# A change to a kernel

A Trainium2 kernel in raw Bass. Each change is traced through the code before it is run; then its result is given, and at the end why.

## The inputs

From the reference program:

~~~python
D_MODEL = 1024
BATCH = 1
SEQ = 512
DEPTH = 1
CHUNK = 64
HEAD_DIM = 64
N_HEADS_FOX = 8
N_HEADS_CHUNK = 8
WIDTH_FOX = N_HEADS_FOX * HEAD_DIM
WIDTH_CHUNK = N_HEADS_CHUNK * HEAD_DIM
LEFT_CHUNKS = 8
BAND_CHUNKS = LEFT_CHUNKS + 1
REL_CLIP = 128
Q_BLOCK = 128
D_FF = 2816
CONV_WIDTH = 3
LN_EPS = 1e-5
N_MOD = 6
PROJ_SIZES = (WIDTH_FOX, WIDTH_FOX, WIDTH_FOX, N_HEADS_FOX,
              WIDTH_CHUNK, WIDTH_CHUNK, WIDTH_CHUNK, D_MODEL, D_MODEL)
PROJ_COLS = sum(PROJ_SIZES)
DEPTH_2 = 2
N_MIXERS = 2
N_META = 16
N_HEADS = 16
QK_NOPE_DIM = 64
QK_ROPE_DIM = 32
QK_HEAD_DIM = QK_NOPE_DIM + QK_ROPE_DIM
V_HEAD_DIM = 64
Q_LORA_RANK = 384
KV_LORA_RANK = 256
ROPE_THETA = 10000.0
POOL_WINDOWS = (2, 4, 8, 16)
N_POOL_GROUPS = len(POOL_WINDOWS)
POOL_GROUP_DIM = D_MODEL // N_POOL_GROUPS
NORM_EPS = 1e-6
N_MLA_LAYERS = len(range(0, DEPTH_2, N_MIXERS))
N_POOL_LAYERS = DEPTH_2 - N_MLA_LAYERS
_drawn_inputs = setup_inputs
def setup_inputs(seed=0):
    out = dict(first_inputs(seed))
    for name, value in second_inputs(seed + 1).items():
        if name != "x":
            out[name + "_2"] = value
    return out
def setup_inputs(seed=0):
    import zlib
    import numpy as np
    out = dict(_drawn_inputs(seed))
    spreads = {}
    factors = {'rel_bias': 2.98, 'conv_b': 5.038, 'b_ada': 2.886, 'ffn_conv_b_2': 5.217}
    for name, (base, spread) in spreads.items():
        noise = np.random.default_rng([zlib.crc32(name.encode()), seed]).standard_normal(out[name].shape)
        drawn = base * np.exp(spread * noise) if base else spread * noise
        out[name] = __import__('jax').numpy.asarray(drawn.astype(out[name].dtype))
    for name, factor in factors.items():
        out[name] = (out[name] * factor).astype(out[name].dtype)
    return out
~~~

## The kernel

This version passes the check below. Parts that the changes do not touch are left out, as marked.

~~~python
from contextlib import ExitStack
import concourse.bass as bass
from concourse import mybir
P = 128
D = 1024
KD = D // P
S1 = 512
META = 16
S2 = S1 + META
H1 = 8
H2 = 16
FF = 2816
# ... lines 13 to 66 left out
def tiles_in(name, k, before=None):
# ... lines 68 to 112 left out
def program(nc, xT, meta, stream, ada, vecs, consts, rel, rope, yT):
    with ExitStack() as ctx:
# ... lines 115 to 162 left out
        (_, w_s1, w_s2, w_e, D6_hi, D6_lo, D5_hi, D5_lo, D7_hi, D7_lo, D4_hi, D4_lo) = region(
            ("below_w_s1", KF * S2, F32), ("w_s1", 2 * S2, F32), ("w_s2", 2 * S2, F32), ("w_e", 2 * S2, F32),
            *((f"D{d}_{part}", 4 * QUAD, F32R) for d in (6, 5, 7, 4) for part in ("hi", "lo")))
        (_, w_s1_odd) = region(("below_w_s1_odd", (KF - 4) * S2, F32), ("w_s1_odd", BLK, F32))
        (_, e5) = region(("below_e5", (KF - 1) * S2, F32), ("e5", 2 * QUAD, F32))
        (_, R, D4, D7, D5, D6) = region(
# ... lines 169 to 223 left out
        kh_ok, kl_ok, qh_ok, ql_ok = sem("kh_ok"), sem("kl_ok"), sem("qh_ok"), sem("ql_ok")
        rel_in, rel_ok, rh_ok, rl_ok = sem("rel_in"), sem("rel_ok"), sem("rh_ok"), sem("rl_ok")
        s1_full, nmax1_ok, p1_ok = sem("s1_full"), sem("nmax1_ok"), sem("p1_ok")
        pt1_full, pt1_act, pt1_dve, pv1_done = sem("pt1_full"), sem("pt1_act"), sem("pt1_dve"), sem("pv1_done")
        inv1_ok, on1_ok, ot1_full = sem("inv1_ok"), sem("on1_ok"), sem("ot1_full")
# ... lines 229 to 261 left out
        df_ok, dh_ok, dl_ok, D_0 = on1_ok, qh_ok, ql_ok, STEPS1
# ... lines 263 to 465 left out
            def wait(self, back=0):
                n = self.base + self.k - back
                self.eng.wait_ge(self.s, n if self.g is None else self.g * self.per + n)
# ... lines 469 to 485 left out
        def head_part(name, par, hi):
            t = {("q", 1): q2_hi, ("q", 0): q2_lo, ("k", 1): k2_hi, ("k", 0): k2_lo}[name, hi]
# ... lines 488 to 558 left out
        def o_split1(p, lo):
            o = SHIFT + ((p // FOX1) * 8 + 4 * lo + p % FOX1) * S1
            return O_split[:, o:o + S1]
        block = ctx.enter_context(nc.Block())
        @block.sync
        def _(sp):
            for k in range(KD):
                sp.dma_start(X[:, k * S2 + META:(k + 1) * S2], xT[k]).then_inc(x_in[k], 16)
            def load_w(n, slot, at=None):
                if at is None:
                    at = n if n > BLK0["forget"] else (n + 1) % (BLK0["forget"] + 1)
                sp.wait_ge(w_lo_ok, n + 1)
                sp.dma_start(w_raw[:, slot * BLK:(slot + 1) * BLK],
                             stream[ds(at, 1)].rearrange("a p c -> p (a c)")).then_inc(w_in[slot], 16)
            def load_ada(n, slot):
                if isinstance(n, int) and n < KD:
                    pass
                elif isinstance(n, int) and n < 2 * KD:
                    sp.wait_ge(x_in[slot], 16)
                    sp.dma_start(ada1_w[:, slot * D:(slot + 1) * D],
                                 ada[ds(n, 1)].rearrange("a p c -> p (a c)")).then_inc(x_in[slot], 16)
                    return
                elif isinstance(n, int) and n < 3 * KD:
                    c, k = divmod(n - 2 * KD, KD)
                    if k in ADA_PE:
                        sp.wait_ge(ada_pe, c * len(ADA_PE) + ADA_PE.index(k) + 1)
                    else:
                        sp.wait_ge(ada_used, c * ADA_DVE + k + 1)
                else:
                    sp.wait_ge(ada_used, n + (2 * ADA_DVE - 3 * KD + 1))
                sp.dma_start(ada_w[:, slot * D:(slot + 1) * D],
                             ada[ds(n, 1)].rearrange("a p c -> p (a c)")).then_inc(ada_in[slot], 16)
            load_w(0, 0)
            for n in range(0, 16):
                load_ada(n, n % KD)
            for n in range(1, 5):
                load_w(n, n % 4)
            sp.dma_start(X[:, :].rearrange("p (k t) -> p k t", k=KD)[:, :, 0:META],
                         meta.rearrange("k p t -> p k t")).then_inc(meta_in, 16)
            for n in range(16, 24):
                load_ada(n, n % KD)
                if n in (17, 19, 23):
                    w = {17: 5, 19: 6, 23: 7}[n]
                    load_w(w, w % 4)
            with sp.Fori(0, 2) as g:
                for j in range(4):
                    for i in (2 * j, 2 * j + 1):
                        load_ada(g * 8 + (24 + i), i)
                    load_w(g * 4 + (8 + j), j, g * 4 + (9 + j))
            for j in range(4):
                for i in (2 * j, 2 * j + 1):
                    load_ada(40 + i, i)
                load_w(16 + j, j)
            for n in range(20, 24):
                load_w(n, n % 4)
            n0 = BLK0["merge"] + RING
            for n in range(24, n0):
                load_w(n, n % 4)
            n1 = n0 + -n0 % 4
            for n in range(n0, n1):
                load_w(n, n % 4)
            turns = (WIN0 - n1) // 4
            with sp.Fori(0, turns) as g:
                for j in range(4):
                    load_w(g * 4 + (n1 + j), (n1 + j) % RING, g * 4 + (n1 + j))
            for n in range(n1 + 4 * turns, WIN0):
                load_w(n, n % 4)
            def load_fast(f):
                n = WIN0 + 4 * f
                if f >= 2:
                    sp.wait_ge(fast_lo, W_0 + 3 * (f - 2) + 2)
                elif f:
                    sp.wait_ge(dl_ok, D_0 + 2)
                else:
                    wait_own_room_read(sp)
                sp.dma_start(quad_out(s1_part(f)), quadrants(n, 1, 0)).then_inc(s1_in[f % 2], 16)
                for x, (i, j) in ((0, (0, 0)), (2, (0, 0)), (1, (0, 1)), (3, (1, 1))):
                    sp.wait_ge(w_lo_ok, n + x + 1)
                    if f and x < 2:
                        sp.wait_ge(s2_ok, 2 * (f - 1) + x + 1)
                    sp.dma_start(quad_out(raw_part(x)), quadrants(n, i, j)).then_inc(w_in[(n + x) % RING], 16)
            for f in range(FAST):
                load_fast(f)
            n1 = BLK0["down_a"]
            for x in range(2):
                sp.wait_ge(s2_ok, 2 * (FAST - 1) + x + 1)
                load_w(n1 + x, (n1 + x) % RING)
            n1 += 2
            turns = (NBLK - n1) // 4
            with sp.Fori(0, turns) as g:
                for j in range(4):
                    load_w(g * 4 + (n1 + j), (n1 + j) % RING, g * 4 + (n1 + j))
            for n in range(n1 + 4 * turns, NBLK):
                load_w(n, n % 4)
            for s in range(2):
                a, b = max(META, HALVES[s][0]), HALVES[s][1]
                for k in (0, 1, 5, 2, 3, 6, 4, 7) if s else range(KD):
                    if s and k >= LAST_DVE:
                        sp.wait_ge(pieces_ok, (3, 5, 6)[k - LAST_DVE])
                    else:
                        sp.wait_ge(xh_ok[s], TAIL_N["down_c"] * KD + k + 1)
                    sp.dma_start(yT[k][:, a - META:b - META], X[:, k * S2 + a:k * S2 + b]).then_inc(out_done, 16)
            sp.wait_ge(out_done, 2 * 16 * KD)
        @block.tensor
        def _(pe):
            cnt_ = {"sq": 0, "norm": 0}
            pe.sem_inc(w_used, RING)
            pe.sem_inc(pt_full, 2)
            def spans(T, name=None):
                return [(0, S1, 0)] if T == S1 else [(*half(s, name), COL2) for s in range(2)]
            def mm_part(out, parts, cuts, start):
                for i, (w, x) in enumerate(parts):
                    for a, b, c0 in cuts:
                        pe.matmul(out[:, c0 + a:c0 + b], w, x[:, a:b], start=start and i == 0, stop=False)
            def mm3(out, w_h, w_l, x_h, x_l, cuts, start, stop):
                last = None
                for i, (w, x) in enumerate(((w_l, x_h), (w_h, x_l), (w_h, x_h))):
                    for a, b, c0 in cuts:
                        last = pe.matmul(out[:, c0 + a:c0 + b], w, x[:, a:b], start=start and i == 0,
                                         stop=stop and i == 2)
                return last
            def begin(name, batch, i, g):
                pe.wait_ge(free[(BATCH[name][batch][2] + i) % 4], free_before(name, batch, i, g) + 1)
            def batch(name, bi, g, n, blocks, tiles, kks, cols, x, T, h_ready=None, between=None, place=None,
                      between_at=0, begin_tile=None):
                done = 0
                for bi_, b in enumerate(blocks):
                    slot = (BLK0[name] + b) % RING
                    kk = kks[bi_] if isinstance(kks, tuple) else kks
                    pe.wait_ge(w_lo_ok, n + (b + 1 + RING))
                    for m in range(tiles):
                        if bi_ == 0:
                            if begin_tile is not None:
                                begin_tile(m)
                            else:
                                begin(name, bi, m, g)
                            if place is not None:
                                place(m)
                        for k in range(kk):
                            kt = done + k
                            if m == 0 and h_ready is not None:
                                pe.wait_ge(h_ready[0], h_ready[1] + kt + 1)
# ... lines 701 to 732 left out
            def attention1():
                def scores(n):
# ... lines 735 to 749 left out
                    for par in range(2):
# ... lines 751 to 755 left out
                        else:
                            lo = 0 if i else P
                            for t in (rel_lo, rel_hi):
                                pe.matmul(out[:, (i - 1) * QB + lo:(i + 1) * QB], ident_r[:, :],
                                          rel_part1(t, p, par)[:, lo:256], start=False, stop=False,
# ... lines 761 to 1351 left out
            def moving(p, i):
                if p in (2, 3, 4, 6):
                    hi, lo = {2: (D6_hi, D6_lo), 3: (D5_hi, D5_lo), 4: (D7_hi, D7_lo), 6: (D4_hi, D4_lo)}[p]
                    return hi[:, i * QUAD:(i + 1) * QUAD], lo[:, i * QUAD:(i + 1) * QUAD]
                k, t = {0: (2 * i, 0), 1: (2 * i + 1, 0), 5: (2 * i + 1, 1)}[p]
                return tuple(x[:, t * QUAD:(t + 1) * QUAD] for x in hx1(k))
            def product(f, p):
                q = 7 * f + p
                wait_lo(pe, f, p)
                if f == 0 and p in (2, 3, 4, 6):
                    pe.wait_ge(dl_ok, D_0 + {2: 1, 3: 2, 4: 3, 6: 4}[p])
# ... lines 1363 to 1487 left out
        def _(gp):
            gp.sem_inc(w_lo_ok, RING)
            gp.sem_inc(fin_ok, 2)
            def lower(n, slot):
                gp.wait_ge(w_hi_ok, n + 1)
                o = slice(slot * BLK, (slot + 1) * BLK)
                gp.tensor_tensor(w_lo[:, o], w_raw[:, o], w_hi[:, o].bitcast(F32), ALU.subtract)\
                  .then_inc(w_lo_ok, 1)
            def lower_pieces(name, a=0, b=RING):
                for n in range(BLK0[name] + a, BLK0[name] + b):
                    gp.wait_ge(w_hi_ok, n + 1)
                    for j in range(4):
                        o = slice(n % RING * BLK + j * 256, n % RING * BLK + (j + 1) * 256)
                        ins = gp.tensor_tensor(w_lo[:, o], w_raw[:, o], w_hi[:, o].bitcast(F32), ALU.subtract)
                    ins.then_inc(w_lo_ok, 1)
            def lower_ahead(name):
                hi, lo = own_room[name]
                for n in range(BLK0[name], BLK0[name] + RING):
                    gp.wait_ge(w_hi_ok, n + 1)
                    o = slice(n % RING * BLK, (n % RING + 1) * BLK)
                    gp.tensor_tensor(lo[:, o], w_raw[:, o], hi[:, o].bitcast(F32), ALU.subtract).then_inc(w_lo_ok, 1)
            def lower1(l):
                for k in POOL_LOWERS:
# ... lines 1511 to 1513 left out
                    gp.tensor_tensor(h1(H_lo, k, 0), h1(work, k % 2, 0), h1(H_hi, k, 0).bitcast(F32), ALU.subtract)\
# ... lines 1515 to 1526 left out
            def lower_heads1():
                def split_q(p, i):
# ... lines 1529 to 1534 left out
                    gp.tensor_tensor(q_lo[:, o], q_raw1(p, i), q_hi[:, o].bitcast(F32), ALU.subtract)\
                      .then_inc(ql_ok, 1)
                def split_k(p):
# ... lines 1538 to 1542 left out
                    gp.tensor_tensor(k_part1(k_lo, p), k_raw1(p), k_part1(k_hi, p).bitcast(F32), ALU.subtract)\
                      .then_inc(kl_ok, 1)
                def split_rel(p):
                    gp.wait_ge(rel_ok, 2 * (p - FOX1) + 2)
                    if p >= FOX1 + 2:
                        gp.wait_ge(s1_full, NQ1 * (p - 1))
                    gp.tensor_copy(rel_part1(rel_hi, p), rel_raw[:, :]).then_inc(rh_ok, 1)
                    gp.wait_ge(rh_ok, p - FOX1 + 1)
                    gp.tensor_tensor(rel_part1(rel_lo, p), rel_raw[:, :], rel_part1(rel_hi, p).bitcast(F32),
                                     ALU.subtract).then_inc(rl_ok, 1)
                split_k(0)
                for i in range(NQ1):
                    split_q(0, i)
                lower_blocks(BLK0["merge"], BLK0["merge"] + RING)
                for p in range(1, PAIRS1):
                    split_k(p)
                    split_q(p, 0)
                    if p >= FOX1:
                        split_rel(p)
                    for i in range(1, NQ1):
                        split_q(p, i)
            def lower_doubled(n):
                slot = n % RING
                gp.wait_ge(w_hi_ok, n + 1)
                parts = zip(doubled(w_lo, n, slot), doubled(w_raw, n, slot), doubled(w_hi, n, slot))
                for i, ((lo, _), (_, raw), (hi, _)) in enumerate(parts):
                    ins = gp.tensor_tensor(lo, raw, hi.bitcast(F32), ALU.subtract)
                    if i == 3:
                        ins.then_inc(w_lo_ok, 1)
            def lower_qk2(p, par):
                for j, name in enumerate(("q", "k")):
                    gp.wait_ge(stg_hi, p * 4 + (2 * par + j + 1))
                    if j:
                        gp.wait_ge(stg_lo, p * 4 + (2 * par + 1))
                    gp.tensor_tensor(head_part(name, par, 0), head_raw(name, p, par),
                                     head_part(name, par, 1).bitcast(F32), ALU.subtract).then_inc(stg_lo, 1)
                gp.wait_ge(stg_lo, p * 4 + (2 * par + 2))
            def finish_o2(p, late):
                c = slice(256, S2) if late else slice(0, 256)
                gp.wait_ge(o_ok, part2(p, 1, late) + 2)
                if not late:
                    gp.wait_ge(o_hi, p + 1)
                gp.tensor_tensor(half2[:, c], half2[:, c], twice2[:, c], ALU.mult).then_inc(two_ok, 1)
                gp.wait_ge(two_ok, p * 2 + (late + 1))
                gp.tensor_tensor(O2[:, c], twice2[:, c], half2[:, c], ALU.subtract).then_inc(fin_ok, 1)
            def lower_o2(p):
                gp.wait_ge(o_hi, p + 2)
                gp.tensor_tensor(OQ_lo[:, ds(p * (2 * S2), S2)], O2[:, :],
                                 OK_hi[:, ds(p * S2 + SHIFT, S2)].bitcast(F32), ALU.subtract).then_inc(o_lo, 1)
            lower(0, 0)
            gp.wait_ge(h_ok, 2)
            lower(1, 1)
            gp.wait_ge(h_ok, 4)
            lower_blocks(2, BLK0["merge"])
            lower_heads1()
            lower_blocks(BLK0["merge"] + RING, BLK0["up_a"])
            lower_ahead("up_a")
            lower1(0)
            lower_blocks(BLK0["up_a"] + RING, WIN0)
            def add_sums(f, part):
                if part == 1:
                    if f:
                        gp.wait_ge(s2_ok, 2 * (f - 1) + 1)
                    gp.wait_ge(s1_in[f % 2], S1_0[f % 2] + 16 * (f // 2 + 1))
                    gp.dma_start(quad_out(s1_part(f)), quadrants(WIN0 + 4 * f, 1, 1), accum_op=ALU.add).then_inc(s1_sum, 16)
                else:
                    wait_raw(gp, f, 2)
                    gp.dma_start(quad_out(raw_part(2)), quadrants(WIN0 + 4 * f, 1, 0), accum_op=ALU.add).then_inc(s3_sum, 16)
            def fast_lower(f, p):
                wait_hi(gp, f, p)
# ... lines 1613 to 1622 stand in the diff
                fast_lower(f, 4)
                fast_lower(f, 6)
                if f + 1 < FAST:
                    add_sums(f + 1, 3)
                    fast_lower(f + 1, 0)
                    fast_lower(f + 1, 1)
            lower_blocks(BLK0["down_a"], BLK0["dqkv"])
            lower_ahead("dqkv")
            lower1(1)
            lower_blocks(BLK0["dqkv"] + RING, BLK0["uq"])
            for n in range(BLK0["uq"], BLK0["uk"]):
                lower_doubled(n)
            lower_blocks(BLK0["uk"], BLK0["wo"])
            gp.wait_ge(w_lo_ok, BLK0["wo"] + RING)
            for par, rows in enumerate(TURNED):
                gp.wait_ge(rope_hi, par + 1)
                gp.tensor_tensor(k2_lo[rows, par * S2:(par + 1) * S2], kr[rows, :],
                                 k2_hi[rows, par * S2:(par + 1) * S2].bitcast(F32), ALU.subtract)\
                  .then_inc(rope_lo, 1)
                gp.wait_ge(rope_lo, par + 1)
            lower_blocks(BLK0["wo"], BLK0["wo"] + 2)
            gp.wait_ge(w_lo_ok, BLK0["wo"] + 2 + RING)
            lower_qk2(0, 0)
            lower_qk2(0, 1)
            lower_blocks(BLK0["wo"] + 2, BLK0["wo"] + 4)
            lower_qk2(1, 0)
            lower_qk2(1, 1)
            with gp.Fori(1, H2 // 2 - 1) as p:
                finish_o2(p - 1, 0)
                lower_qk2(p + 1, 0)
                finish_o2(p - 1, 1)
                lower_qk2(p + 1, 1)
                lower_o2(p - 1)
            for p in (H2 // 2 - 2, H2 // 2 - 1):
                finish_o2(p, 0)
                finish_o2(p, 1)
                lower_o2(p)
            def lower_one(name, b):
                lower(BLK0[name] + b, (BLK0[name] + b) % RING)
            def add_x(name, s):
                j = TAIL_N[name]
                for k in range(WEIGH_ADD):
                    gp.wait_ge(wm_ok[s], j * KD + k + 1)
                    x = hf(X, k, s, name)
                    gp.tensor_tensor(x, x, hf(work, k % 2, s, name), ALU.add).then_inc(xh_ok[s], 1)
            lower_blocks(BLK0["wo"] + RING, BLK0["up_b"])
            lower_ahead("up_b")
            add_x("wo", 1)
            lower_blocks(BLK0["up_b"] + RING, BLK0["pool"])
            gp.wait_ge(w_lo_ok, BLK0["pool"] + RING)
            gp.wait_ge(w_hi_ok, BLK0["pool"] + 2)
            gp.sem_inc(w_lo_ok, 2)
            lower_pieces("up_c", 0, 4)
            add_x("pool", 1)
            lower_blocks(BLK0["up_c"] + 4, NBLK)
            def over_root(k):
                m = hf(m_out, k, 1, "down_c")
                gp.tensor_tensor(m, m, hf(RS, 0, 1, "down_c"), ALU.mult).then_inc(pieces_ok, 1)
            def add_last(k, n):
                gp.wait_ge(pieces_ok, n)
                x = hf(X, k, 1, "down_c")
                gp.tensor_tensor(x, x, hf(m_out, k, 1, "down_c"), ALU.add).then_inc(pieces_ok, 1)
            gp.wait_ge(rs2_ok[1], 7)
            over_root(5)
            over_root(6)
            add_last(5, 1)
            over_root(7)
            add_last(6, 2)
            add_last(7, 4)
        @block.scalar
        def _(act_):
# ... lines 1694 to 1834 left out
            def split(n, T, hi, scale=None, shift=None):
                for k in range(n):
# ... lines 1837 to 1843 left out
                    copy(hi(k), ht(work, k % 2, T)).then_inc(t_hi, 1)
# ... lines 1845 to 1882 left out
            def stage_head(p, par, j):
                name = ("q", "k")[j]
                copy(head_part(name, par, 1), head_raw(name, p, par)).then_inc(stg_hi, 1)
            def attention2():
                pairs, U = H2 // 2, 10
                def exps(p, t, first):
                    i, q0, qn, ke, c0 = tile2(t)
                    act_.wait_ge(nmax_ok, p * U + (t + 1))
                    if t >= 5 or not first:
                        act_.wait_ge(pt_full, p * U + (t - 2))
                    act_.activation(p_buf2(t)[0:qn, 0:ke], scores2(t), ACT.Exp,
                                    bias=small[0:qn, t % 2:t % 2 + 1]).then_inc(p_ok, 1)
                def turn_sums(p, par, late, first=False):
                    if not first:
                        act_.wait_ge(o_ok, part2(p, par, late, 2) + 2)
                    act_.wait_ge(pv_done, part2(p, par, late))
                    r = o_part2(inv2, par, late)
                    act_.activation(r, o_psum2(par, late, 1), ACT.Ln).then_inc(ln_ok, 1)
                    act_.wait_ge(ln_ok, part2(p, par, late))
                    act_.activation(r, r, ACT.Exp, scale=-1.0).then_inc(inv_ok, 1)
                def round_o(p):
                    act_.wait_ge(fin_ok, p * 2 + 4)
                    copy(OK_hi[:, ds(p * S2 + SHIFT, S2)], O2[:, :]).then_inc(o_hi, 1)
                def weights(p, t, first):
                    par = t // 5
                    act_.wait_ge(pt_full, p * U + (t + 3))
                    if not first:
                        act_.wait_ge(pv_done, part2(p, par, 0, 2))
                    copy(pt2(par, 0, 0, QB), PS[:, 2, 512 * (t % 2):512 * (t % 2) + QB]).then_inc(pt0_ok, 1)
                def step(p, t, first, last):
                    par, pos = divmod(t, 5)
                    exps(p, t, first)
                    if pos == 2:
                        weights(p, t - 2, first)
                    if first and t == 2:
                        upper("uv", RING + 1)
                    if pos == 0 and not first:
                        turn_sums(p - 1, par, 1)
                    if pos == 2 and not (first and par == 0):
                        turn_sums(*before2(p, par), 0, first)
                    if pos >= 3 and not last:
                        if pos == 3:
                            act_.wait_ge(s_full, p * U + (par * 5 + 5))
                        stage_head(p + 1, par, pos - 3)
                    if t == 9 and not first:
                        round_o(p - 1)
                act_.sem_inc(o_hi, 1)
                over_pairs(act_, pairs, U, step)
                p = pairs - 1
                turn_sums(p, 0, 1)
                turn_sums(p, 1, 0)
                turn_sums(p, 1, 1)
                round_o(p)
            def fast_upper(f, p):
                q = 7 * f + p
                wait_src(act_, f, p)
                wait_slot(act_, q)
                copy(fast_part(w_hi, q), fast_src(f, p)).then_inc(fast_hi if p < 3 else w_hi_ok, 1)
            def keep(f, kind, c):
                if f:
                    act_.wait_ge(c_ok, E_0 + 4 * (f - 1) + (1 if kind == 5 else 3) + c)
                elif kind == 5:
                    act_.wait_ge(dl_ok, D_0 + 2)
                wait_product(act_, f, {1: 0, 2: 2, 5: 3}[kind], c)
                copy(e_buf(kind, c), acc_of(f, c, 1 if kind == 5 else 2)).then_inc(e_ok, 1)
            def last_tap(g, m, u):
                act_.wait_ge(mid_ok, 2 * (g - 1) + m // 2 + 1)
                act_.activation(ht(work, m, S1), u, ACT.Identity, bias=v1("conv", g * 16 + 4 * m + 3),
# ... lines 1951 to 1958 stand in the diff
                    wait_product(act_, f, 6, m - 2)
                last_tap(CLASSIC + f, m, fast_u(f, m))
            def gate_silu(g, j):
                wait_out(act_, "up_a", 0, 2 * j, g)
                y = ht(work, 2 * j, S1)
                act_.activation(y, y, ACT.Silu).then_inc(s_ok, 1)
            def round_mid(k):
                act_.wait_ge(mid_ok, k + 1)
                if k < 2:
                    act_.wait_ge(fast_lo, W_0 + 3 * (FAST - 2) + 2)
                elif k < 4:
                    act_.wait_ge(fast_lo, W_0 + 3 * FAST)
                elif k < 6:
                    act_.wait_ge(c_ok, E_0 + 4 * FAST)
                else:
                    act_.wait_ge(w_used, BLK0["down_a"] + RING)
                copy(ht(mid1_hi, k, S1), ht(mid_f, k, S1)).then_inc(midh_ok, 1)
            def ffn1():
                def take(g, u, behind_taps=None):
                    for m in range(4):
                        wait_tile(act_, "up_a", 0, m, g)
                        if g:
                            last_tap(g, m, u(m))
                        else:
                            act_.activation(ht(work, m, S1), u(m), ACT.Identity, bias=v1("conv", 4 * m + 3),
                                            scale=v1("conv", 4 * m + 2)).then_inc(y_ok, 1)
                    if behind_taps is not None:
                        behind_taps()
                    for j in range(2):
                        gate_silu(g, j)
                upper("up_a", RING + 1)
                take(0, turn0, lambda: upper("up_a", RING + 2))
                upper("up_a", RING + 3)
                behind_first()
                stage("up_a", 1, lambda bi: take(1, psum1))
                for d, (hi, x) in enumerate(((D6_hi, D6), (D5_hi, D5), (D7_hi, D7), (D4_hi, D4))):
                    act_.wait_ge(df_ok, D_0 + (2 if d == 3 else 1))
                    copy(hi[:, :], x[:, :]).then_inc(dh_ok, 1)
                for p in range(3):
                    fast_upper(0, p)
                take(2, psum1)
                for f in range(FAST):
                    g = CLASSIC + f
                    if f:
                        fast_tap(f - 1, 2)
                        fast_tap(f - 1, 3)
                    fast_upper(f, 3)
                    keep(f, 1, 0)
                    keep(f, 1, 1)
                    fast_upper(f, 4)
                    if f:
                        gate_silu(g - 1, 0)
                    fast_upper(f, 5)
                    keep(f, 2, 0)
                    keep(f, 2, 1)
                    if f:
                        gate_silu(g - 1, 1)
                    if f == FAST - 1:
                        round_mid(0)
                        round_mid(1)
                    fast_upper(f, 6)
                    keep(f, 5, 0)
                    keep(f, 5, 1)
                    if f + 1 < FAST:
                        fast_upper(f + 1, 0)
                        fast_upper(f + 1, 1)
                    else:
                        upper("down_a", 0)
# ... lines 2027 to 2364 left out
        def _(v):
            cnt_ = {"r0": 0, "mean": 0, "hi": 0}
# ... lines 2367 to 2404 left out
            def split(n, T, make, hi, lo, beside):
                for k in range(n + 1):
                    if k < n:
                        if k >= 2:
                            v.wait_ge(h_ok, cnt_["hi"])
# ... lines 2410 to 2412 left out
                    if k:
                        cnt_["hi"] += 1
                        v.wait_ge(t_hi, cnt_["hi"])
                        v.tensor_tensor(lo(k - 1), ht(work, (k - 1) % 2, T), hi(k - 1).bitcast(F32), ALU.subtract)\
# ... lines 2417 to 2481 left out
            def lower_h(k):
                cnt_["hi"] += 1
                v.wait_ge(t_hi, cnt_["hi"])
                v.scalar_tensor_tensor(hl(k), ht(XC, k), mod[:, k:k + 1], hh(k).bitcast(F32), ALU.add, ALU.subtract)\
# ... lines 2486 to 2543 left out
            chain.done(v.scalar_tensor_tensor(fa, fa, 0.0, fb, ALU.min, ALU.subtract))
# ... lines 2545 to 2559 left out
            chain.done(v.tensor_tensor(fa, fb, F_bf[0:8, :], ALU.subtract))
# ... lines 2561 to 2564 left out
            chain.done(v.tensor_tensor(fb, fa, F_tmp[0:8, :], ALU.subtract))
            chain.wait()
            v.tensor_copy(F_bf[64:72, :], fb).then_inc(f_ok, 1)
            def attention1():
                def far(p):
                    v.wait_ge(rel_in, 16 * (p - FOX1 + 1))
                    for par in range(2):
                        x = rel_raw[:, par * 256:(par + 1) * 256]
                        v.tensor_scalar(x, x, v1("rel_far", 2 * (p - FOX1) + par), None, ALU.subtract)\
# ... lines 2574 to 2595 left out
                def take_out(p):
                    v.wait_ge(o1_hi, p + 1)
                    v.tensor_tensor(o_split1(p, 1), o_turned1(), o_split1(p, 0).bitcast(F32), ALU.subtract)\
# ... lines 2599 to 2669 left out
            def take_merge(g):
# ... lines 2671 to 2681 left out
                for m in range(4):
                    v.wait_ge(mh_ok, g * 4 + (m + 1))
                    o = (g * 4 + m) * S1
                    v.tensor_tensor(mg_lo[:, ds(o, S1)], acc[:, m * S1:(m + 1) * S1],
                                    mg_hi[:, ds(o, S1)].bitcast(F32), ALU.subtract).then_inc(ml_ok, 1)
# ... lines 2687 to 2705 left out
            def means1(l, s):
# ... lines 2707 to 2713 left out
                chain.done(v.scalar_tensor_tensor(col1(s, 1), stat1(s, 1), -1.0 / D, col1(s, 7), ALU.mult, ALU.subtract))
# ... lines 2715 to 2741 left out
            def deviation1(l, s):
# ... lines 2743 to 2762 left out
                if l == 0:
# ... lines 2764 to 2766 left out
                    chain.done(v.tensor_scalar(m, m, lnc[:, 17:18], ALPHA, ALU.subtract, ALU.mult))
# ... lines 2768 to 2792 left out
            def lower1(l, s, k):
                v.wait_ge(hi1_ok, tile1(l, s, k))
                w, hi, lo = h1(work, k % 2, s), h1(H_hi, k, s).bitcast(F32), h1(H_lo, k, s)
                v.tensor_tensor(lo, w, hi, ALU.subtract).then_inc(hh1_ok, 1)
# ... lines 2797 to 2830 left out
                    v.wait_ge(xp1_ok, k + 1)
                    v.tensor_tensor(x1(k), x1(k), gate[:, 0:S1], ALU.add).then_inc(xa_ok, 1)
                v.wait_ge(xa_ok, 2 * KD)
            def ffn(up, T, layer, y0, mid0, a=0):
                def body(g, psum=lambda m: psumT(m, T)):
                    for j in range(2):
                        for tap in range(2):
                            for m in (2 * j, 2 * j + 1):
                                if tap == 0:
                                    v.wait_ge(y_ok, g * 4 + (y0 + m + 1))
                                elif m == 2 * j:
                                    chain.wait()
                                y, u = ht(work, m, T), psum(m)
                                s = 1 + tap
                                b = max(a, s)
                                w = v1("conv", g * 16 + (layer * 8 * KF + 4 * m + 1 - tap))
                                ins = v.scalar_tensor_tensor(y[:, b:], u[:, b - s:T - s], w, y[:, b:], ALU.mult, ALU.add)
                                chain.done(ins) if tap == 0 else ins.then_inc(free[m], 1)
                    for j in range(2):
                        v.wait_ge(s_ok, g * 2 + (mid0 + j + 1))
                        wait_out(v, up, 0, 2 * j + 1, g)
                        y = ht(work, 2 * j + 1, T)[:, a:]
                        v.tensor_tensor(y, ht(work, 2 * j, T)[:, a:], y, ALU.mult).then_inc(mid_ok, 1)
                    for j in range(2):
                        v.wait_ge(midh_ok, g * 2 + (mid0 + j + 1))
                        o = (g * 2 + j) * S2 + a
                        v.tensor_tensor(mid_lo[:, ds(o, T - a)], ht(work, 2 * j + 1, T)[:, a:],
                                        mid_hi[:, ds(o, T - a)].bitcast(F32), ALU.subtract).then_inc(midl_ok, 1)
                loop(11, 4, body)
            def ffn1():
                def taps(g, j, u):
                    for tap in range(2):
                        for m in (2 * j, 2 * j + 1):
                            if tap == 0:
                                v.wait_ge(y_ok, g * 4 + m + 1)
                            elif m == 2 * j:
                                chain.wait()
                            y, s = ht(work, m, S1), 1 + tap
                            w = v1("conv", g * 16 + (4 * m + 1 - tap))
                            ins = v.scalar_tensor_tensor(y[:, s:], u(m)[:, 0:S1 - s], w, y[:, s:], ALU.mult, ALU.add)
                            chain.done(ins) if tap == 0 else ins.then_inc(free[m], 1)
                def gated(g, j):
                    v.wait_ge(s_ok, g * 2 + j + 1)
                    wait_out(v, "up_a", 0, 2 * j + 1, g)
                    v.tensor_tensor(ht(mid_f, 2 * g + j, S1), ht(work, 2 * j, S1), ht(work, 2 * j + 1, S1), ALU.mult)\
                        .then_inc(mid_ok, 1)
                def body(g, u):
                    taps(g, 0, u)
                    taps(g, 1, u)
                    gated(g, 0)
                    gated(g, 1)
                def signs():
                    w = vec[:, VEC["conv"] + 16 * CLASSIC + 8:VEC["conv"] + 16 * 11 + 8]
                    w = w.rearrange("p (g x) -> p g x", x=16)[:, :, 0:8].rearrange("p g (m t) -> p g m t", t=4)[:, :, :, 0:3]
                    chain.done(v.tensor_scalar(w, w, -1.0, None, ALU.mult))
                def whole(k):
                    cols = slice(k * S2, (k + 2) * S2)
                    h, l = (t[:, cols].rearrange("p (k t) -> p k t", t=S2)[:, :, META:] for t in (H_hi, H_lo))
                    chain.done(v.tensor_tensor(R[:, k * S1:(k + 2) * S1].rearrange("p (k t) -> p k t", t=S1),
                                               h.bitcast(F32), l.bitcast(F32), ALU.add))
                def operands():
                    chain.wait()
                    parts = R[:, :].rearrange("p (i j t) -> p i j t", i=4, j=2)
                    b11, b12, b21, b22 = (parts[:, :, j, t * QUAD:(t + 1) * QUAD] for j in range(2) for t in range(2))
                    d6, d5, d7, d4 = (d[:, :].rearrange("p (i t) -> p i t", i=4) for d in (D6, D5, D7, D4))
                    chain.done(v.tensor_tensor(d5, b11, b12, ALU.subtract))
                    chain.done(v.tensor_tensor(d7, b22, b12, ALU.subtract))
                    chain.wait()
# ... lines 2899 to 2910 stand in the diff
                    v.tensor_tensor(fast_part(w_lo, q), fast_src(f, p), fast_part(w_hi, q).bitcast(F32), ALU.subtract)\
                        .then_inc(fast_lo, 1)
                def sum2(f):
                    v.wait_ge(s1_sum, 16 * (f + 1))
                    wait_raw(v, f, 0)
                    if f:
                        v.wait_ge(fast_lo, W_0 + 3 * f)
                    v.tensor_tensor(s2_part, s1_part(f), raw_part(0), ALU.add).then_inc(s2_ok, 1)
                def sum4(f):
                    wait_raw(v, f, 1)
                    v.wait_ge(fast_lo, W_0 + 3 * f + 1)
                    v.tensor_tensor(s2_part, s2_part, raw_part(1), ALU.add).then_inc(s2_ok, 1)
                def join(f, p, c):
                    wait_product(v, f, p, c)
                    if p == 4:
# ... lines 2926 to 2931 stand in the diff
                def lower_mid(k):
                    v.wait_ge(midh_ok, k + 1)
                    v.tensor_tensor(ht(mid1_lo, k, S1), ht(mid_f, k, S1), ht(mid1_hi, k, S1).bitcast(F32), ALU.subtract)\
                        .then_inc(midl_ok, 1)
                body(0, turn0)
                add_means()
                wait_own_room_read(v)
                whole(0)
                whole(2)
                body(1, psum1)
                whole(4)
# ... lines 2943 to 2954 stand in the diff
                        fast_lower(f, 2)
                    fast_lower(f, 3)
                    sum4(f)
                    if f:
                        taps(g - 1, 1, lambda m: fast_u(f - 1, m))
                    fast_lower(f, 5)
                    if f:
                        gated(g - 1, 0)
                        gated(g - 1, 1)
                    if f + 1 < FAST:
                        sum2(f + 1)
                    else:
                        lower_mid(0)
                        lower_mid(1)
                    join(f, 4, 0)
                    join(f, 4, 1)
                    join(f, 5, 0)
                    join(f, 5, 1)
                    taps(g, 0, u)
                lower_mid(2)
                lower_mid(3)
                taps(10, 1, lambda m: fast_u(FAST - 1, m))
                lower_mid(4)
                lower_mid(5)
                gated(10, 0)
                gated(10, 1)
                for k in range(6, KF):
                    lower_mid(k)
            take_first1("out", 2)
            norm1("out", 2)
            ffn1()
            v.wait_ge(meta_ok, 2)
            chain.done(v.tensor_reduce(RS[:, 128:144], PS[:, 0, 512:512 + KD * META].rearrange("p (k t) -> p t k", t=META),
                                       AX.X, ALU.add))
            chain.wait()
            v.tensor_scalar(RS[:, 144:160], RS[:, 128:144], 1.0 / D, RMS_EPS, ALU.mult, ALU.add).then_inc(meta_ok, 1)
            v.wait_ge(meta_ok, 5)
            chain.done(v.scalar_tensor_tensor(RS[:, 192:208], RS[:, 176:192], -0.5, RS[:, 176:192], ALU.mult, ALU.mult))
            chain.wait()
            chain.done(v.tensor_tensor(RS[:, 192:208], RS[:, 192:208], RS[:, 144:160], ALU.mult))
            chain.wait()
            chain.done(v.scalar_tensor_tensor(RS[:, 208:224], RS[:, 192:208], 1.5, RS[:, 176:192], ALU.add, ALU.mult))
            chain.wait()
            for k in range(KD):
                v.scalar_tensor_tensor(RS[:, 256 + k * META:256 + (k + 1) * META], X[:, k * S2:k * S2 + META],
                                       v1("mix_pre", k), RS[:, 208:224], ALU.mult, ALU.mult).then_inc(meta_ok, 1)
            v.wait_ge(meta_ok, 6 + KD)
            v.tensor_tensor(metas(H_lo), RS[:, 256:256 + KD * META].rearrange("p (k t) -> p k t", k=KD),
                            metas(H_hi).bitcast(F32), ALU.subtract).then_inc(meta_ok, 1)
            take_first1("down_a", 5)
            norm1("down_a", 5)
            def scaled(src, gain, i0):
                return lambda k, out: v.scalar_tensor_tensor(out, src(k), v1(gain, i0 + k), RS[:, :],
                                                             ALU.mult, ALU.mult)
            def add_four(n4, name=None):
                v.wait_ge(sq4_ok, 4 * n4)
                w = [full_row(work, i, name) for i in range(4)]
                rs = full_row(RS, 0, name)
                chain.done(v.tensor_tensor(rs, w[0], w[1], ALU.add))
                chain.done(v.tensor_tensor(w[2], w[2], w[3], ALU.add))
                chain.wait()
                v.tensor_tensor(rs, rs, w[2], ALU.add).then_inc(sum4_ok, 1)
            def root(s, c, name=None, out=None, room=None):
                a_, b_, r0 = (hf(work, i, s, name) for i in (0, 1, 3))
                v.wait_ge(ln2_ok[s], c)
                chain.done(v.tensor_scalar(b_, psum_half(sums_at(s, c), s, name), 1.0 / D, RMS_EPS, ALU.mult, ALU.add))
                v.wait_ge(r02_ok[s], c)
                chain.done(v.scalar_tensor_tensor(a_, r0, -0.5, r0, ALU.mult, ALU.mult))
# ... lines 3023 to 3073 left out
            def lower_h(s, base, h0, k):
                v.wait_ge(hi_ok[s], h0 + k + 1)
                v.tensor_tensor(hf(H_lo, k, s), hf(work, k % 2, s), hf(H_hi, k, s).bitcast(F32), ALU.subtract)\
# ... lines 3077 to 3103 left out
            def make_bands():
# ... lines 3105 to 3115 left out
                for g in range(4):
# ... lines 3117 to 3121 left out
                    chain.done(v.scalar_tensor_tensor(band(g), ones_of(g + 1)[:, 16:], 1.0 / w, ones_of(0)[:, 16:],
                                                      ALU.mult, ALU.subtract))
# ... lines 3124 to 3126 left out
                    ins = v.tensor_tensor(band0(g), cut_of(g), ones_of(0)[:, 16:32], ALU.subtract)
# ... lines 3128 to 3180 left out
            def lower_kv(k):
                cnt_["hi"] += 1
                v.wait_ge(t_hi, cnt_["hi"])
                v.tensor_tensor(ht(c_lo, 3 + k, S2), ht(K2, 2 + k, S2), ht(c_hi, 3 + k, S2).bitcast(F32),
                                ALU.subtract).then_inc(h_ok, 1)
# ... lines 3186 to 3396 left out
~~~

## The check

Each version is built for the chip and then run in the instruction-level simulator with its race detector on. The run must end, and the outputs must be finite and agree with the reference within bounds. A version can fail by a data race, a semaphore race, a deadlock, NaN or inf, wrong values, a read of memory that it has not written, or a refusal by the build. The simulator fills memory that was never written with NaN and refuses most reads of bytes that still belong to an earlier tile.

## Change 1, to the kernel above

~~~diff
--- before.py
+++ after.py
@@ -1613,10 +1613,17 @@
                 q = 7 * f + p
                 gp.tensor_tensor(fast_part(w_lo, q), fast_src(f, p), fast_part(w_hi, q).bitcast(F32), ALU.subtract)\
                   .then_inc(w_lo_ok, 1)
+            def lower_operand(d):
+                hi, lo, x = ((D6_hi, D6_lo, D6), (D5_hi, D5_lo, D5), (D7_hi, D7_lo, D7), (D4_hi, D4_lo, D4))[d]
+                gp.wait_ge(dh_ok, D_0 + d + 1)
+                gp.tensor_tensor(lo[:, :], x[:, :], hi[:, :].bitcast(F32), ALU.subtract).then_inc(dl_ok, 1)
             add_sums(0, 1)
             add_sums(0, 3)
+            for d in range(3):
+                lower_operand(d)
             fast_lower(0, 0)
             fast_lower(0, 1)
+            lower_operand(3)
             for f in range(FAST):
                 if f + 1 < FAST:
                     add_sums(f + 1, 1)
@@ -1951,8 +1958,6 @@
                                 scale=v1("conv", g * 16 + 4 * m + 2)).then_inc(y_ok, 1)
             def fast_tap(f, m):
                 if m < 2:
-                    if f == 0:
-                        act_.wait_ge(dl_ok, D_0 + 4)
                     act_.wait_ge(c_ok, E_0 + 4 * f + 3 + m)
                 else:
                     act_.wait_ge(c_ok, E_0 + 4 * f + 1 + (m - 2))
@@ -2899,12 +2904,6 @@
                     v.scalar_tensor_tensor(d6, d5, -1.0, b22, ALU.mult, ALU.subtract).then_inc(df_ok, 1)
                     v.wait_ge(df_ok, D_0 + 1)
                     v.scalar_tensor_tensor(d4, d6, -1.0, b21, ALU.mult, ALU.subtract).then_inc(df_ok, 1)
-                def lower_operand(d):
-                    if d == 3:
-                        chain.wait()
-                    hi, lo, x = ((D6_hi, D6_lo, D6), (D5_hi, D5_lo, D5), (D7_hi, D7_lo, D7), (D4_hi, D4_lo, D4))[d]
-                    v.wait_ge(dh_ok, D_0 + d + 1)
-                    v.tensor_tensor(lo[:, :], x[:, :], hi[:, :].bitcast(F32), ALU.subtract).then_inc(dl_ok, 1)
                 def fast_lower(f, p):
                     wait_hi(v, f, p)
                     q = 7 * f + p
@@ -2926,6 +2925,8 @@
                         v.wait_ge(e_ok, E_0 + 6 * f + 5 + c)
                         v.tensor_tensor(acc_of(f, c, 3), acc_of(f, c, 2), e_buf(5, c), ALU.add).then_inc(c_ok, 1)
                     else:
+                        if f == 0:
+                            chain.wait()
                         v.wait_ge(e_ok, E_0 + 6 * f + 3 + c)
                         u = fast_u(f, c)
                         v.tensor_tensor(u, u, w_e[:, 2 * c * QUAD:2 * (c + 1) * QUAD], ALU.add).then_inc(c_ok, 1)
@@ -2943,12 +2944,9 @@
                 whole(6)
                 operands()
                 sum2(0)
-                for d in range(3):
-                    lower_operand(d)
                 fast_lower(0, 2)
                 body(2, psum1)
                 signs()
-                lower_operand(3)
                 for f in range(FAST):
                     g, u = CLASSIC + f, (lambda m: fast_u(f, m))
                     if f:
~~~

### Trace

1. The diff in order.
 - Pool: new `lower_operand(d)` reads D6/D5/D7/D4 and their `_hi`, writes `_lo`, waits `dh_ok`, increments `dl_ok`. d = 0..2 run after `add_sums(0, 3)`; d = 3 runs after `fast_lower(0, 1)`.
 - Scalar `fast_tap`: `act_.wait_ge(dl_ok, D_0 + 4)` for f = 0, m < 2 is gone.
 - Vector: the definition of `lower_operand` and its `chain.wait()` for d = 3 are gone.
 - Vector `join`, branch p = 5, f = 0: `chain.wait()` is added.
 - Vector `ffn1`: four calls of `lower_operand` are gone.

2. New Pool operands. Each is a [128, 1024] `tensor_tensor` with a fp32 view of `hi` as second input and an F32R output, all in SBUF. This is the form of `lower`, which also writes 1024 columns from `w_raw` and `w_hi`. The engine has no PSUM access, and none of these names is in PSUM. Each core works on its own 16 partitions of inputs and output alike, so no earlier Pool output on another core's partitions is read.

3. Are the bytes written before Pool reads them? Vector writes d5 and d7 under `chain.done`, then `chain.wait()`, then d6 with `df_ok` D_0+1, waits for it, then d4 with D_0+2. Scalar waits D_0+1 for d = 0, 1, 2 and D_0+2 for d = 3, copies to `hi`, and increments `dh_ok`. Pool waits D_0+d+1: values D_0+1, +2, +3, +4 for D6, D5, D7, D4. Both table orders are (6, 5, 7, 4). Each wait therefore carries the copy of that operand and, through Scalar, the Vector write of `x`.

4. Semaphore counts. `dl_ok` is `ql_ok`, `dh_ok` is `qh_ok`, D_0 = STEPS1. `ql_ok` was raised in `split_q`, itself on Pool. The four new increments now come from that same engine, later in its order. The total is still D_0+4, and completions carry 1 = D6, 2 = D5, 3 = D7, 4 = D4 as before. The readers (sync D_0+2, PE 1, 2, 3, 4 for p = 2, 3, 4, 6, `keep` D_0+2) mean the same operands.

5. Could the new `_lo` writes hit the room's previous tenants? `wait_own_room_read(v)` stands before `whole(0)` on Vector. `operands()` follows, `df_ok` passes to Scalar, `dh_ok` to Pool. The order reaches Pool transitively. The `_lo` tiles are listed beside `w_s1`, `w_s2` and `w_e` as separate members of one region, so the early DMA into `w_s1` does not share bytes with them.

6. Could a later writer overwrite raw D tiles while Pool reads them? Vector's own program order used to guard this, together with the waits that follow its increments.
 - `s1_part(1)` by DMA and `e5` by Scalar wait `dl_ok` D_0+2, unchanged, hence after the D6 and D5 reads.
 - `body(2)` writes `mid_f` tiles 4 and 5. It preceded the D4 lowering in the old code without destroying D4. D7, D5 and D6 follow D4 in the listed region, so the low tiles 4 and 5 lie under all four.
 - `gated(3)` at f = 1 writes tiles 6 and 7; `gated(9)` at the last f would write 18 and 19, and `gated(10)` 20 and 21. R alone is 4096 columns, nearly eight tiles of 528, and it must start above tiles 2 and 3 because `body(1)` runs between `whole(2)` and `whole(4)`; D4 therefore starts near tile 11 or higher, first reached at f = 3 or later.
 - By then Vector has taken `y_ok` of m = 2, 3 for f = 0, which Scalar produces after `wait_product(act_, f, 6, ...)`. Product 6 of f = 0 waits `dl_ok` D_0+4. All four Pool reads are complete. This place closes.

7. What did the removed Scalar wait protect? `signs()` negates `vec` at +8..+15 of each group from CLASSIC = 3, t = 0..2: taps and scale of m = 2 and 3. It ends in `chain.done`. The old `lower_operand(3)` did `chain.wait()` and its `dl_ok` increment told Scalar. Now question: can `fast_tap(0, 2)` read the scale at `4 * m + 2` before the negation lands?

8. `c_ok` values for f = 0: joins (4,0), (4,1) give E_0+1, +2; (5,0), (5,1) give +3, +4. The new `chain.wait()` sits before the join (5,0) instruction, but the joins (4,0) and (4,1) also come after `signs()` on Vector, so E_0+1 and higher carry `signs()`. `fast_tap(0, 2)` itself waits E_0+1, which already carries the negation. `fast_tap(0, 0)` waits E_0+3. Its call is in lines left out; `taps` counts `y_ok` at g*4+m+1 with `taps(g, 0, u)` first, at the end of f, and Scalar calls `fast_tap(f - 1, 2)` only at the head of the next f. The m = 0 tap is thus earlier on Scalar's queue, and its wait carries the negation too. The m = 0, 1 taps read columns at +2, +3, +6, +7, which `signs()` leaves alone.

9. Vector's own reads. `taps(3, 0, u)` reads unchanged columns. `taps(3, 1, ...)` in f = 1 reads negated columns after `chain.wait()`. `body(2)` uses group 2, outside the negated range. No other chained result was left pending for the deleted wait: `operands` waits within itself, and `body`'s chains are waited in its taps.

10. Deadlock question: Pool now stalls on `dh_ok` before `fast_lower(0, 0)`. Scalar's four D copies come before its `fast_upper(0, p)`, which the old `fast_lower(0, 0)` already needed, and they need `df_ok` only. Vector reaches `operands()` after `body(1)`; the classic blocks that PE needs are lowered on Pool by `lower_blocks(..., WIN0)`, ahead of the new code. Vector's `sum2(0)` needs `s1_sum`, and `add_sums(0, 1)` comes before `lower_operand(0)`. It sits behind `operands()`, so no cycle forms.

11. Downstream: sync's `load_fast(1)` waits D_0+2, given by Pool before `add_sums(1, 1)` waits for that load's `s1_in[1]`. Product 6 waits D_0+4, given before Pool's loop. Middle trips (f = 3, say) and the last use no new wait: the added chain wait is under f == 0. For f = 0 it runs twice, the second time already satisfied. The join's `c_ok` increments need Scalar's `e_ok`, and `keep(0, 5, c)` needs D_0+2, available early.

12. Weighing. The riskiest new access is Scalar's read of the negated scale in `fast_tap(0, 2)`; it is closed by the join after `signs()` that raises `c_ok` to E_0+3, taken by the m = 0 tap. The raw D reads on Pool are closed by `dh_ok` at the start and `dl_ok` through the products at the end. The subtraction and its inputs are the same, so values should hold. The forecast is that it passes; the remaining doubt lies in the omitted call positions and region bounds.

Verdict before the run: it passes the check (chance of passing: 88 in 100).

### Result

The version failed with a data race.

~~~text
RaceCondition: Single-core race (core 0)
WRITE(w_s1_odd) without proper synchronization with prior op READ(D6) which is DVE instruction #510, but this WRITE is only synchronized with DVE instructions through #509. The current op is SDMA packets on HWDGE queue of SP (qSPDynamicHW) engines 0,1,2,3,4,5,6,7,8,9,10,11,12,13,14,15 (#131 on engine 0).
Prior Instruction I-16661 : DVE TensorScalarPtr wait:S[on1_ok]>=33 out=[dt.float32@D4_set:[[1024, 128], [1, 1024]]] in=[dt.float32@D6_set:[[1024, 128], [1, 1024]], -1, dt.float32@R_set+512:[[4096, 128], [1024, 4], [1, 256]]] op0=AluOpType.mult reverse0=False op1=AluOpType.subtract reverse1=False apply_transpose=False is_tensor_scalar_addr=False is_scalar_tensor_tensor=True is_tensor_tensor_scan=False negate_second_output=False  update:S[on1_ok]++1
Current Instruction I-344 :  SP DMACopy wait:S[ql_ok]>=34 out=[dt.float32@w_s1_odd_set:[[1024, 128], [256, 4], [1, 256]]] in=[dt.float32@stream_set+9568512:[[1024, 128], [131072, 4], [1, 256]]] queue=qSPDynamicHW mode=Copy oob_is_err=True cce_op=AluOpType.bypass single_packet=False ant_dge_precooked=True  update:S[rel_in]+=16
~~~

## Trying a fix

The write of `w_s1_odd` is the load in `load_fast(1)`; it waits `ql_ok` 34, which is `dl_ok` at `D_0 + 2`, so `D_0` is 32. The earlier read is Vector #510, which makes D4 from D6 after `on1_ok` 33 and raises `df_ok` to 34; the load is ordered only through #509. Before the change Vector raised `dl_ok` after `operands()`, so that count covered #510. Now Pool raises it after Scalar's copies of D6 and D5, which need only `df_ok` 33. Moving `lower_operand` to Pool set this off. The load must also wait `df_ok` at `D_0 + 2`, the increment of #510 itself; its `dl_ok` wait stays for Pool's reads. The `e5` write in `keep` needs no mending: Scalar already waits that `df_ok` count before copying D4.

~~~diff
--- before.py
+++ after.py
@@ -629,4 +629,5 @@
                     sp.wait_ge(fast_lo, W_0 + 3 * (f - 2) + 2)
                 elif f:
+                    sp.wait_ge(df_ok, D_0 + 2)
                     sp.wait_ge(dl_ok, D_0 + 2)
                 else:
~~~

The load now follows the D4 instruction by its own increment and still follows Pool's D6 and D5 reads. No count changes, and `operands()` reaches `df_ok` 34 without needing `load_fast(1)`, so no cycle is added. The remaining risk is another ordering once carried by Vector's `dl_ok`, above all product 6 no longer following `body(2)`; its accumulator waits are left out. A pass is likely. Chance of passing: 82 in 100.

The patched version passed the check.

The run confirms that the missing edge was the fault and that no further race hid behind it in this check; the patched version was not run on a chip. The patch cures the fault and keeps Pool's four subtractions. It adds no ordering of the load that the kernel did not have before the change. Scalar's `df_ok` wait ahead of the D5 copy could be raised instead, at the price of holding that copy for D4; that form was not run.

## Why change 1 failed

A buffer may be overwritten only after all its readers, and a wait orders only what precedes the increments it counts. The Trainium skill's page "Trainium Architecture — The Big Picture" says that engines run in parallel and synchronise only through semaphores.

On a chip the order is equally absent. Yet d4 is released by the same increment that starts two copies and two Pool subtractions before the DMA, so it would likely finish first. Actual damage is unclear and not run.

The trace in hindsight. Step 6 failed: "`s1_part(1)` by DMA and `e5` by Scalar wait `dl_ok` D_0+2, unchanged, hence after the D6 and D5 reads." It asked only about Pool's new reads and dropped Vector's d4, a further reader of D6, although the same step had noted that "Vector's own program order used to guard this". Step 3 held the needed facts: Scalar waits D_0+1 for d = 0, 1, 2, and d4 signals D_0+2. Step 4 is true in saying that the values mean the same operands, but it stopped there and did not ask what else the producer's order carried. Step 11 looked at `load_fast(1)` only for progress, and what it says of that is true; it did not ask what the wait orders. Step 12 ranked another access riskiest, and its forecast of a pass was wrong.

To carry over. When an increment moves to another engine, even with its count unchanged, list every earlier access the old engine's order carried to each waiter, and find another path for each one that the waiter still needs. For a buffer about to be overwritten, include readers that only computed another operand from it.
